# A change to a kernel

A Trainium2 kernel in raw Bass for eight cores. Each change is traced through the code before it is run; then its result is given, and at the end why.

## The inputs

From the reference program:

~~~python
D_MODEL = 1024
BATCH = 8
SEQ = 4096
DEPTH = 1
DEC_BATCH = 8
DEC_SEQ = 64
CHUNK = 64
HEAD_DIM = 64
SSM_WIDTH = D_MODEL // 2
SSM_HEADS = SSM_WIDTH // HEAD_DIM
SSM_GROUPS = 2
D_STATE = 128
CONV_W = 4
CONV_DIM = SSM_WIDTH + 2 * SSM_GROUPS * D_STATE
ATTN_WIDTH = D_MODEL - SSM_WIDTH
ATTN_HEADS = ATTN_WIDTH // HEAD_DIM
KV_HEADS = 2
Q_PER_KV = ATTN_HEADS // KV_HEADS
WINDOW = 128
WIN_CHUNKS = WINDOW // CHUNK
D_FF = 256 * math.ceil(8 * D_MODEL / (3 * 256))
IN_COLS = SSM_WIDTH + CONV_DIM + SSM_HEADS + ATTN_WIDTH + 2 * KV_HEADS * HEAD_DIM
V_COL_START = IN_COLS - KV_HEADS * HEAD_DIM
LN_EPS = 1e-5
RMS_EPS = 1e-5
DEEPNORM_ALPHA = (2.0 * DEPTH) ** 0.25
DEEPNORM_BETA = (8.0 * DEPTH) ** -0.25
def setup_inputs(seed: int = 0) -> dict:
    key = jax.random.key(seed)
    ks = jax.random.split(key, 24)
    f32 = jnp.float32
    def nrm(k, shape, scale):
        return scale * jax.random.normal(k, shape, f32)
    x_prompt = nrm(ks[0], (BATCH, SEQ, D_MODEL), 1.0)
    x_sample = nrm(ks[1], (DEC_BATCH, DEC_SEQ, D_MODEL), 1.0)
    state_conv = nrm(ks[2], (DEPTH, DEC_BATCH, CONV_W - 1, CONV_DIM), 1.0)
    state_ssm = nrm(ks[3], (DEPTH, DEC_BATCH, SSM_HEADS, HEAD_DIM, D_STATE), 0.1)
    cache_k = nrm(ks[4], (DEPTH, DEC_BATCH, WINDOW, KV_HEADS, HEAD_DIM), 1.0)
    cache_v = nrm(ks[5], (DEPTH, DEC_BATCH, WINDOW, KV_HEADS, HEAD_DIM), 1.0)
    w_in = nrm(ks[6], (DEPTH, D_MODEL, IN_COLS), D_MODEL ** -0.5)
    w_in = w_in * jnp.where(jnp.arange(IN_COLS) >= V_COL_START, DEEPNORM_BETA, 1.0).astype(f32)
    conv_w = nrm(ks[7], (DEPTH, CONV_W, CONV_DIM), CONV_W ** -0.5)
    conv_b = nrm(ks[8], (DEPTH, CONV_DIM), 0.01)
    dt0 = jnp.exp(jax.random.uniform(ks[9], (DEPTH, SSM_HEADS), f32, math.log(1e-3), math.log(1e-1)))
    dt_bias = dt0 + jnp.log(-jnp.expm1(-dt0))
    a_log = jnp.log(jax.random.uniform(ks[10], (DEPTH, SSM_HEADS), f32, 1.0, 16.0))
    d_skip = 1.0 + nrm(ks[11], (DEPTH, SSM_HEADS), 0.1)
    ssm_norm_w = 1.0 + nrm(ks[12], (DEPTH, SSM_WIDTH), 0.02)
    attn_sinks = nrm(ks[13], (DEPTH, ATTN_HEADS), 0.5)
    w_out = nrm(ks[14], (DEPTH, D_MODEL, D_MODEL), DEEPNORM_BETA * D_MODEL ** -0.5)
    ln1_g = 1.0 + nrm(ks[15], (DEPTH, D_MODEL), 0.02)
    ln1_b = nrm(ks[16], (DEPTH, D_MODEL), 0.02)
    w_gate = nrm(ks[17], (DEPTH, D_MODEL, D_FF), D_MODEL ** -0.5)
    w_up = nrm(ks[18], (DEPTH, D_MODEL, D_FF), D_MODEL ** -0.5)
    w_down = nrm(ks[19], (DEPTH, D_FF, D_MODEL), DEEPNORM_BETA * D_FF ** -0.5)
    ln2_g = 1.0 + nrm(ks[20], (DEPTH, D_MODEL), 0.02)
    ln2_b = nrm(ks[21], (DEPTH, D_MODEL), 0.02)
    return {'x_prompt': x_prompt, 'x_sample': x_sample, 'state_conv': state_conv, 'state_ssm': state_ssm,
            'cache_k': cache_k, 'cache_v': cache_v, 'w_in': w_in, 'conv_w': conv_w, 'conv_b': conv_b,
            'dt_bias': dt_bias, 'a_log': a_log, 'd_skip': d_skip, 'ssm_norm_w': ssm_norm_w,
            'attn_sinks': attn_sinks, 'w_out': w_out, 'ln1_g': ln1_g, 'ln1_b': ln1_b, 'w_gate': w_gate,
            'w_up': w_up, 'w_down': w_down, 'ln2_g': ln2_g, 'ln2_b': ln2_b}
~~~

## The kernel

This version passes the check below. Parts that the changes do not touch are left out, as marked.

~~~python
import numpy as np
import ml_dtypes
from contextlib import ExitStack
import concourse.bass as bass
import concourse.mybir as mybir
from concourse.bass_utils import run_bass_kernel_spmd
F32 = mybir.dt.float32
BF16 = mybir.dt.bfloat16
F32R = mybir.dt.float32r
AF = mybir.ActivationFunctionType
ALU = mybir.AluOpType
ALPHA = 2.0 ** 0.25
LN_EPS = 1e-5
RMS_EPS = 1e-5
IDF, TRI, MST, ONE, CW, CBI, DTB, ALOG, SNK, TOKM, MHALF = 0, 128, 256, 384, 512, 544, 552, 560, 568, 576, 577
G1C, B1C, DSK, WN, L1G, L1B, L2G, L2B, NCF = 584, 592, 600, 608, 1120, 2144, 3168, 4192, 5216
IDB, BIAS, NCB = 0, 128, 2176
NPC, RING = 43, 6
P_Z, P_Q, P_KV, P_X, P_G, P_D = 0, 2, 4, 5, 9, 31
def interleave(main, side, first=0):
    out, n, done = [], len(main) - first, 0
    for k, item in enumerate(main):
        out.append(item)
        if k >= first:
            due = len(side) * (k - first + 1) // n
            out += side[done:due]
            done = due
    return out + side[done:]
def build(NP=32):
    nc = bass.Bass("TRN2", target_bir_lowering=False)
    TALL = NP * 128
    NT = NP // 4 + 1
    LAST = NT - 1
    NB = [1] + [4] * (NP // 4)
    def g0(t):
        return 4 * t - 3 if t else 0
    def row0(t, b):
        return (4 * (t - 1) + b) * 128
    def din(name, shape, dt=F32):
        return nc.dram_tensor(name, shape, dt, kind="ExternalInput").ap()
    def dout(name, shape, dt=F32):
        return nc.dram_tensor(name, shape, dt, kind="ExternalOutput").ap()
# ... lines 43 to 47 left out
    cf_d = din("cf", [128, NCF])
# ... lines 49 to 63 left out
    wscr = nc.dram_tensor("wscr", [NPC, 128, 2048], BF16, kind="Internal").ap()
    wscr_v = [wscr[i].rearrange("p (k c) -> p k c", c=256) for i in range(NPC)]
    es = ExitStack()
    with es:
        def sb(name, shape, dt=F32):
            return es.enter_context(nc.sbuf_tensor("sb_" + name, shape, dt))
        def sem(name):
            return es.enter_context(nc.semaphore(name))
        cf = sb("cf", [128, NCF])
# ... lines 73 to 76 left out
        slots = [sb(f"slot{i}", [128, 8, 256], BF16) for i in range(RING)]
# ... lines 78 to 80 left out
        xb = hT[:].rearrange("p a b -> p (a b)").rearrange("p (b c) -> p b c", b=4)
# ... lines 82 to 88 left out
        def sample(*dims):
            n, o = int(np.prod(dims)), taken[0]
            taken[0] += n
            ap = free_b[:, o:o + n]
            return ap if len(dims) == 1 else ap.rearrange("p (a b) -> p a b", b=dims[1])
        decay_s = sample(2048).bitcast(F32).rearrange("p (h l) -> p h l", h=8)
        MT_s, xT_s, UPP_s, UQ_s = sample(8, 128), sample(8, 128), sample(8, 128), sample(4, 128)
# ... lines 96 to 99 left out
        UPP = sb("up", [128, 8, 512], BF16)
        UQ = sb("uq", [128, 4, 512], BF16)
        UZ = sb("uz", [128, 4, 512], BF16)
# ... lines 103 to 105 left out
        MT = [pre_ld[:, 1024 + 512 * i:1536 + 512 * i].bitcast(BF16).rearrange("p (h l) -> p h l", h=8)
              for i in range(2)]
        L_t = sb("L", [128, 8, 128])
        L = L_t[:]
# ... lines 110 to 117 left out
        halo = sb("halo", [128, 8, 3], BF16)
        halo_s = sb("halo_s", [128, 8, 3])
        S = sb("S", [128, 512])
        Sbf = sb("Sb", [128, 512], BF16)
        F1 = [sb(f"F1{i}", [128, 512]) for i in range(2)]
        acc = F1
# ... lines 124 to 128 left out
        PT = [xT[:, 2 * i:2 * i + 2, :] for i in range(2)]
# ... lines 130 to 142 left out
        def ln_small(k):
            return {n_: sb(f"{k}_{n_}", [128, w]) for n_, w in (("st", 12), ("mv", 2), ("ve", 1), ("rstd", 1), ("nmr", 1))}
        ln1 = [ln_small(f"l1{i}") for i in range(5)]
        ln2 = [ln_small(f"l2{i}") for i in range(5)]
        def ix(t, b):
            return b if t else 4
        def nd(t):
            return 5 if t == 1 else 4
        def rows(t, b):
            return hb[t % 2][b] if t else hbS
        def cols(b):
            return slice(b * 128, (b + 1) * 128)
        def x_of(t, kc, b):
            return xT[:, kc, cols(b)] if t else xT_s[:, kc, :]
        def up_of(t, c, b):
            return UPP[:, c, cols(b)] if t else UPP_s[:, c, :]
        def pre_of(t):
            return Upre if t else Upre_s
        def decay_of(t):
            return decay if t else decay_s
        def MT_of(t, par):
            return MT[par] if t else MT_s
        def e_of(t, k, b):
            n8 = nd(t if t else 1) * 8
            o = k * n8 + 8 * ix(t, b)
            return edt[:, o:o + 8]
        banks = [es.enter_context(nc.psum_tensor(f"bank{2 * i}", [128, 1024], F32)) for i in range(4)]
        def bank(k):
            return banks[k // 2][:, k % 2 * 512:(k % 2 + 1) * 512]
        def pair(k):
            return banks[k // 2][:]
        def cfc(off, n):
            return cf[:, off:off + n]
# ... lines 176 to 184 left out
            "pe_dn", "pe_ini", "pe_gus", "pe_hts"))
        act_ab, act_tap, act_silu, act_dt, act_edt, act_sb, act_sq, act_n1, act_n2, act_kvo = map(sem, (
            "act_ab", "act_tap", "act_silu", "act_dt", "act_edt", "act_sb", "act_sq", "act_n1", "act_n2", "act_kvo"))
        dve_init, dve_kvh, dve_hal, dve_halo, dve_cv, dve_dt, dve_dtA, dve_cum, dve_L, dve_xdt, dve_xdte, dve_MT = map(
            sem, ("dve_init", "dve_kvh", "dve_hal", "dve_halo", "dve_cv", "dve_dt", "dve_dtA", "dve_cum", "dve_L",
                  "dve_xdt", "dve_xdte", "dve_MT"))
        dve_S, dve_F1, dve_g, dve_gn, dve_den, dve_l1, dve_l2, dve_so, dve_hts, dve_zs = map(sem, (
            "dve_S", "dve_F1", "dve_g", "dve_gn", "dve_den", "dve_l1", "dve_l2", "dve_so", "dve_hts", "dve_zs"))
        pool_rms, pool_l1, pool_l2, pool_h, pool_y = map(sem, (
            "pool_rms", "pool_l1", "pool_l2", "pool_h", "pool_y"))
        d_cf, d_cb, d_halo, d_ini, d_out, d_tok, d_tail, d_so, d_wout, d_wdt = map(sem, (
            "d_cf", "d_cb", "d_halo", "d_ini", "d_out", "d_tok", "d_tail", "d_so", "d_wout", "d_wdt"))
        d_conv = [sem(f"d_conv{i}") for i in range(15)]
        d_first = [sem(f"d_first{i}") for i in range(P_G)]
        d_store = [sem(f"d_store{i}") for i in range(P_G)]
        d_xbs, d_xs, d_ys, d_rows = sem("d_xbs"), sem("d_xs"), sem("d_ys"), sem("d_rows")
# ... lines 201 to 204 left out
        def chunks(w):
            return 8 if w < P_D or (w - P_D) % 3 < 2 else 6
# ... lines 207 to 218 left out
                        if st == "st" and (tt, b) in ((0, 0), (LAST, 3)):
                            s_.append(("so", tt, 0))
                slots_.append(s_)
            return slots_
        def projections(t):
            out = [("kvh", t, 0)]
            tiles = [0, 1] if t == 1 else [t]
            for st, n in (("z", 2), ("q", 2), ("k", 1), ("v", 1), ("kvo", 1), ("hal", 1), ("x", 4)):
                for i in range(n):
                    out += [(st, u, i) for u in tiles if st != "kvo" or u in (0, LAST)]
                if st == "v":
                    out.append(("dt", t, 0))
            return out
        def norm2(t):
            return [(t, b) for b in range(4)] + ([(0, 0)] if t == 1 else [])
        ORDER = [("xb", 0, 0), ("xb", 1, 0), ("ini", 0, 0), ("xt", 0, 0)] + [("xt", 1, c) for c in range(4)]
        left = []
        for t in range(1, NT + 1):
            side = list(left)
            if t > 2:
                for n, (u, b) in enumerate(norm2(t - 2)):
                    side.insert(min(len(side), 2 * n + 1), ("la", u, b))
                side += [("lb", u, b) for u, b in norm2(t - 2)]
            if t > 1:
                side += [("ht", t - 1, c) for c in range(8)]
                if t == 2:
                    side += [("hts", 0, 0), ("ha", 0, 0)]
                side += [("ha", t - 1, 0)]
            proj = projections(t) if t < NT else []
            ORDER += interleave(proj, side, 1) if proj else side
            conv = []
            for u in ([0, 1] if t == 1 else [t] if t < NT else []):
                for c in range(9):
                    conv += [("cv", u, c)] if c < 8 else [("halo", u, 0)]
                    conv += [("cs", u, c - 1)] if c else []
            gu = [("gu", t - 1, i) for i in range(11)] if t > 1 else []
            ORDER += interleave(gu, conv) if gu else conv
            if t + 1 < NT:
                ORDER.append(("xb", t + 1, 0))
            dn = [("dn", t - 1, u) for u in range(4 * nd(t - 1))] if t > 1 else []
            xts = [("xt", t + 1, c) for c in range(4)] if t + 1 < NT else []
# ... lines 260 to 277 left out
            stage_count[item[0]] = stage_count.get(item[0], 0) + 1
            seq[item] = stage_count[item[0]]
        def no(st, t, i=0):
            return seq[(st, t, i)]
        LOADS, load_no, slot_sum = [], {}, []
        for it in range(1, NT + 1):
            for t, ws in ((it, range(P_G)), (it - 1, range(P_G, NPC))):
                if 1 <= t < NT:
                    for w in ws:
                        n = load_no[(t, w)] = len(LOADS)
                        LOADS.append((t, w))
                        slot_sum.append((slot_sum[n - RING] if n >= RING else 0) + 16 * (n >= P_G))
        def group(w):
            return ((w - P_G) // 2, 2) if w < P_D else (11 + (w - P_D) // 3, 3)
        def slot_of(t, w):
            return load_no[(max(t, 1), w)] % RING
        def piece_here(e, t, w):
            n = load_no[(max(t, 1), w)]
            if n < P_G:
                e.wait_ge(d_first[w], 16)
            else:
                e.wait_ge(d_slot[n % RING], slot_sum[n])
        def used(t, w):
            if w < 2:
                return pe_z, no("z", t, w)
            if w < 4:
                return pe_q, 2 * no("q", t, w - 2)
            if w == P_KV:
                if t in (1, LAST):
                    return pe_kvo, 1 if t == 1 else 2
                return pe_v, no("v", t)
            if w < P_G:
                return (pe_tail, 4 + w - P_X + 1) if t == LAST else (pe_x, 2 * no("x", t, w - P_X))
            if w < P_D:
                i, up = (w - P_G) // 2, (w - P_G) % 2
                return (pe_gus, 2 * i + 1 + up) if t == 1 else (pe_gu, 4 * no("gu", t, i) - 1 + up)
            return pe_dn, no("dn", t, (w - P_D) // 3 * nd(t) + nd(t) - 1)
        def kbs(gb):
            return [1] if gb == 1 else [0, 1]
        HN, n = {}, 0
        for st, t, i in ORDER:
# ... lines 319 to 324 left out
        EV, BK = {}, {}
        def ev_part(key, less):
            return EV[key][0], EV[key][1] - less
        def sp_program():
            e = nc.sync
            e.dma_start(out=cb[:], in_=cb_d[:, :]).then_inc(d_cb, 16)
            e.dma_start(out=cf[:, 0:L1G], in_=cf_d[:, 0:L1G]).then_inc(d_cf, 16)
            e.dma_start(out=halo_s[:].rearrange("p a b -> p (a b)"), in_=halo_d[:, :]).then_inc(d_halo, 16)
            e.dma_start(out=kvtok[:, 0:128], in_=ck_d[:, :]).then_inc(d_ini, 16)
            e.dma_start(out=kvtok[:, 128:256], in_=cv_d[:, :]).then_inc(d_ini, 16)
            e.dma_start(out=sbuf_s[:], in_=sinit_d[:, :]).then_inc(d_ini, 16)
            def load(n):
                t, w = LOADS[n]
                e.wait_ge(*used(*LOADS[n - RING]))
                if w < P_G:
                    e.wait_ge(d_store[w], 16)
                elif t == 1:
                    e.wait_ge(d_conv[group(w)[0]], 16 * group(w)[1])
                nk = chunks(w)
                e.dma_start(out=slots[n % RING][:, 0:nk, :], in_=wscr_v[w][:, 0:nk, :]).then_inc(d_slot[n % RING], 16)
            def store(w):
                piece_here(e, 1, w)
                e.dma_start(out=wscr_v[w], in_=slots[w % RING][:]).then_inc(d_store[w], 16)
            def load_x(t):
                for b in range(4):
                    if t >= 3:
                        e.wait_ge(d_y[t % 2][b], 16 * ((t - 1) // 2))
                    r0 = row0(t, b)
                    e.dma_start(out=hb[t % 2][b][:], in_=x_d[r0:r0 + 128, :]).then_inc(d_x[b], 16)
            for w in range(P_G):
                store(w)
            e.dma_start(out=hbS[0:64, :], in_=xs_d[:, :]).then_inc(d_xs, 16)
            load_x(1)
            e.dma_start(out=cf[:, L1G:], in_=cf_d[:, L1G:]).then_inc(d_rows, 16)
            for n in range(P_G, len(LOADS)):
                t, w = LOADS[n]
                if w == P_D and t + 1 < NT:
                    load_x(t + 1)
                load(n)
            e.wait_ge(d_out, 16 * 2)
            e.wait_ge(d_tok, 16 * 4)
            e.wait_ge(d_tail, 16 * 2)
            e.wait_ge(d_so, 16 * 2)
            e.wait_ge(d_ys, 16)
            for j in range(2):
                for b in range(4):
                    e.wait_ge(d_y[j][b], 16 * len(range(2 - j, NT, 2)))
        def pool_program():
            e = nc.gpsimd
            def convert(w):
                n = chunks(w) * 256
                e.dma_start(out=wscr[w][:, 0:n], in_=wp_d[w][:, 0:n]).then_inc(d_conv[group(w)[0]], 16)
            def rsqrt(var, s, mine, n):
                e.tensor_scalar(out=s["ve"][:], in0=var, scalar1=LN_EPS, scalar2=None, op0=ALU.add).then_inc(mine, 1)
                e.wait_ge(mine, n + 1)
                e.tensor_tensor(out=s["rstd"][:], in0=s["ve"][:], in1=mhalf, op=ALU.pow).then_inc(mine, 1)
                e.wait_ge(mine, n + 2)
                e.tensor_scalar(out=s["nmr"][:], in0=s["mv"][:, 0:1], scalar1=s["rstd"][:], scalar2=-1.0, op0=ALU.mult,
                                op1=ALU.mult).then_inc(mine, 1)
            def affine(dst, gcol, bcol, mine, n):
                e.tensor_tensor(out=dst[:], in0=dst[:], in1=cfc(gcol, 1024), op=ALU.mult).then_inc(mine, 1)
                e.wait_ge(mine, n + 1)
                e.tensor_tensor(out=dst[:], in0=dst[:], in1=cfc(bcol, 1024), op=ALU.add).then_inc(mine, 1)
            def load_cast(w):
                n = load_no[(1, w)]
                if n >= RING:
                    e.wait_ge(*used(1, LOADS[n - RING][1]))
                    e.wait_ge(d_store[LOADS[n - RING][1]], 16)
                e.dma_start(out=slots[n % RING][:].rearrange("p k c -> p (k c)"), in_=wp_d[w]).then_inc(d_first[w], 16)
            def load_rows(t):
                for b in range(4):
                    r0 = row0(t, b)
                    e.dma_start(out=xb[:, b, :], in_=x_d[r0:r0 + 128, :]).then_inc(d_xb[b], 16)
            l1n, l2n, hn, yn = [0], [0], [0], [0]
            for st, t, i in ORDER:
                gb = g0(t) + i
                if st == "xb":
                    if t == 0:
                        e.dma_start(out=xb_s[0:64, :], in_=xs_d[:, :]).then_inc(d_xbs, 16)
                        load_cast(0)
                    else:
                        if t > 2:
                            e.wait_ge(pe_gu, 4 * no("gu", t - 2, 10))
                        if t != 2:
                            load_rows(t)
                        if t == 1:
                            for w in range(1, RING):
                                load_cast(w)
                            e.dma_start(out=wdt[:].rearrange("p k c -> p (k c)"), in_=w_dt_d[:, :]).then_inc(d_wdt, 16)
                            for w in range(RING, P_G):
                                load_cast(w)
                            e.dma_start(out=wout[:].rearrange("p k c -> p (k c)"), in_=w_out_d[:, :]).then_inc(d_wout, 16)
                            e.wait_ge(pe_xt, no("xt", 1, 3))
                            load_rows(2)
                            for w in range(P_G, NPC):
                                convert(w)
                elif st == "kvo":
                    e.wait_ge(act_kvo, no("kvo", t))
                    if t == 0:
                        e.dma_start(out=ks_d[0:64, :], in_=ck_d[64:128, :]).then_inc(d_out, 16)
                        e.dma_start(out=vs_d[0:64, :], in_=cv_d[64:128, :]).then_inc(d_out, 16)
                        e.dma_start(out=ks_d[64:128, :], in_=kvtok[0:64, 0:128]).then_inc(d_tok, 16)
                        e.dma_start(out=vs_d[64:128, :], in_=kvtok[0:64, 128:256]).then_inc(d_tok, 16)
# ... lines 428 to 438 left out
                elif st == "oa":
                    e.wait_ge(dve_l1, 3 * no("oa", t, i))
                    rsqrt(ln1[ix(t, i)]["mv"][:, 1:2], ln1[ix(t, i)], pool_l1, l1n[0])
                    l1n[0] += 3
                elif st == "ha":
                    e.wait_ge(*((pe_ht, no("ht", t, 7)) if t else (pe_hts, 1)))
                    if t == 0:
                        e.wait_ge(d_rows, 16)
                    for b in range(NB[t]):
                        affine(rows(t, b), L1G, L1B, pool_h, hn[0])
                        hn[0] += 2
                elif st == "la":
                    e.wait_ge(dve_l2, 3 * no("la", t, i))
                    rsqrt(ln2[ix(t, i)]["mv"][:, 1:2], ln2[ix(t, i)], pool_l2, l2n[0])
                    l2n[0] += 3
# ... lines 454 to 463 left out
        def pe_program():
            e = nc.tensor
            def claim(ks, key, n=1):
                for k in ks:
                    if released[k]:
                        e.wait_ge(*released[k])
                emptied[ks[0]] += n
                for k in ks:
                    released[k] = (evac[ks[0]], emptied[ks[0]])
                EV[key], BK[key] = released[ks[0]], ks[0]
                return ks[0]
            rot = {"dense": 0, "pair": 0, "ht": 0, "dn": 0, "gu": 0}
            def dense(key, n=1):
                rot["dense"] += 1
                return bank(claim([rot["dense"] % 4], key, n))
            def two(key, n=1, tail_=False):
                rot["pair"] += 1
                k = 2 + 2 * (rot["pair"] % 3) if not tail_ else 4 + 2 * (rot["pair"] % 2)
                return claim([k, k + 1], key, n)
            e.wait_ge(d_cb, 16)
            for st, t, i in ORDER:
                nb, gb = (NB[t] if t < NT else 0), g0(t) + i
                T, par = nb * 128, gb % 2
                if st == "xt":
                    k = two(("xt", t, i))
                    pt = bank(k).bitcast(BF16)
                    if t == 0:
                        e.wait_ge(d_xbs, 16)
                        e.wait_ge(dve_init, 1)
                        for c in range(8):
                            m = e.transpose(pt[:, cols(c)], xb_s[:, cols(c)], ident_b)
# ... lines 495 to 498 left out
                            for b in range(4):
                                m = e.transpose(pt[:, cols(4 * c + b)], xb[:, b, cols(2 * i + c)], ident_b)
                    m.then_inc(pe_xt, 1)
                elif st == "ini":
                    e.wait_ge(d_ini, 48)
                    e.wait_ge(d_cf, 16)
                    pt = bank(two(("ini", 0), 2))
                    e.transpose(pt[:, 0:128], kvtok[:, 0:128], ident_f).then_inc(pe_ini, 1)
                    pt = bank(two(("ini", 1), 2))
                    for c in range(4):
                        m = e.transpose(pt[:, cols(c)], sbuf_s[:, cols(c)], ident_f)
                    m.then_inc(pe_ini, 1)
                elif st == "z":
                    if i == 0:
                        for c in range(nb):
                            e.wait_ge(*EV[("xt", t, c)])
                    piece_here(e, t, P_Z + i)
                    sl = slots[slot_of(t, P_Z + i)]
                    for b in range(0, nb, 2):
                        pt = dense(("z", t, i, b))
                        for bb in range(b, min(b + 2, nb)):
                            for kc in range(8):
                                m = e.matmul(pt[:, (bb - b) * 256:(bb - b + 1) * 256], x_of(t, kc, bb), sl[:, kc, :],
                                             start=kc == 0, stop=kc == 7)
                        m.then_inc(pe_z if b + 2 >= nb else pe_zh, 1)
                elif st in ("q", "x"):
                    w = (P_Q if st == "q" else P_X) + i
                    piece_here(e, t, w)
                    sl = slots[slot_of(t, w)]
                    for cc in range(2):
                        pt = dense((st, t, 2 * i + cc))
                        for kc in range(8):
                            m = e.matmul(pt[:, 0:T], sl[:, kc, cols(cc)], xT[:, kc, :] if t else xT_s[:, kc, :],
                                         start=kc == 0, stop=kc == 7)
# ... lines 533 to 567 left out
                elif st == "dtb":
# ... lines 569 to 572 left out
                    e.matmul(bank(k)[:, 0:n8], tri_f, d2, start=True, stop=True)
                    e.matmul(bank(k)[:, n8:2 * n8], ones_f, d2, start=True, stop=True).then_inc(pe_cum, 1)
                elif st == "sc":
                    b, g = i // 2, i % 2
                    gb = g0(t) + b
                    if b == 0:
                        e.wait_ge(dve_kvh, t + 1)
                        e.wait_ge(*EV[("k", t)])
                        for f in (2, 3):
                            e.wait_ge(*EV[("q", t, f)])
                    k = two(("sc", t, i))
                    for kb in kbs(gb):
                        pt = bank(k + kb)
# ... lines 586 to 605 left out
                elif st == "fa":
                    if i == 0:
                        e.wait_ge(act_silu, no("cs", max(t, 1), 7))
                    k = two(("fa", t, i), 3)
                    for c in range(4):
# ... lines 611 to 624 left out
                elif st == "ya":
# ... lines 626 to 634 left out
                    else:
                        e.wait_ge(*EV[("ini", 1)])
                    for g in range(2):
                        m = e.matmul(bank(k + 1)[:, g * 256:(g + 1) * 256], up_of(t, 6 + g, i),
# ... lines 639 to 648 left out
                elif st == "so":
                    e.wait_ge(*EV[("st", t, nb - 1)])
                    k = two(("so", t))
                    for c in range(4):
# ... lines 653 to 716 left out
                elif st == "dn":
                    dq, b = i // nd(t), i % nd(t)
                    if i == 0:
                        e.wait_ge(*EV[("gu", t, 21, 1)])
                        if t == 1:
                            e.wait_ge(*EV[("gus", 10)])
# ... lines 723 to 734 left out
        def act_program():
# ... lines 736 to 739 left out
            for st, t, i in ORDER:
                nb, gb = (NB[t] if t < NT else 0), g0(t) + i
                T, par = nb * 128, gb % 2
                if st == "xt" and i % 2 == 0:
                    e.wait_ge(pe_xt, no("xt", t, i))
                    pt = bank(BK[("xt", t, i)]).bitcast(BF16)
                    if t == 0:
                        e.copy(out=xT_s[:].rearrange("p c t -> p (c t)"), in_=pt).then_inc(EV[("xt", t, i)][0], 1)
                    else:
                        e.copy(out=xT[:, 2 * i:2 * i + 2, :].rearrange("p c t -> p (c t)"), in_=pt).then_inc(
                            EV[("xt", t, i)][0], 1)
                elif st == "ini":
                    e.wait_ge(*ev_part(("ini", 1), 1))
                    e.copy(out=Sbf[:], in_=bank(BK[("ini", 1)])).then_inc(EV[("ini", 1)][0], 1)
                elif st == "z":
                    if i == 0 and t > 1:
                        e.wait_ge(dve_g, g0(t))
                    for b in range(0, nb, 2):
                        nn = min(2, nb - b)
# ... lines 759 to 770 left out
                elif st == "q":
                    e.wait_ge(pe_q, 2 * no("q", t, i) - 1)
                    e.copy(out=UQ[:, 2 * i, :] if t else UQ_s[:, 2 * i, :],
                           in_=bank(BK[("q", t, 2 * i)])[:, 0:T]).then_inc(EV[("q", t, 2 * i)][0], 1)
                elif st == "k":
                    e.wait_ge(pe_k, no("k", t))
                    e.wait_ge(dve_kvh, t + 1)
                    for g in range(2):
                        gs = slice(g * 64, (g + 1) * 64)
                        e.copy(out=kT[gs, g, 128:640] if t else kT_s[gs, g, 128:256],
                               in_=bank(BK[("k", t)])[gs, 0:T]).then_inc(EV[("k", t)][0], 1)
                elif st == "kvo":
                    if t:
                        e.wait_ge(d_tok, 32)
                    else:
                        e.wait_ge(dve_kvh, 1)
                    e.wait_ge(pe_kvo, no("kvo", t))
                    e.copy(out=kvtok[:], in_=bank(BK[("kvo", t)])[:, 0:256]).then_inc(EV[("kvo", t)][0], 1)
                    e.wait_ge(*EV[("kvo", t)])
                    e.nop().then_inc(act_kvo, 1)
                elif st == "x":
                    if i == 0:
# ... lines 793 to 796 left out
                    if t in (0, LAST):
                        p0, tl = (96, tail) if t else (32, tail_s)
                        if t and i == 0:
                            e.wait_ge(dve_g, g0(t))
                        e.wait_ge(pe_tail, (4 if t else 0) + i + 1)
                        e.copy(out=tl[p0:p0 + 32, i * 256:(i + 1) * 256],
                               in_=bank(BK[("tail", t, i)])[p0:p0 + 32, 0:256]).then_inc(EV[("tail", t, i)][0], 1)
                        if i == 3:
                            e.wait_ge(*EV[("tail", t, i)])
                            e.dma_start(out=(convp_d if t else convs_d)[:, :],
                                        in_=tl[125:128, :] if t else tl[61:64, :]).then_inc(d_tail, 16)
                elif st == "cv":
                    a = i % 2
                    if i >= 2:
                        e.wait_ge(act_silu, no("cs", t, i - 2))
                    elif t == 1:
                        e.wait_ge(act_silu, no("cs", 0, 6 + i))
                    elif t > 1 and i == 0:
                        e.wait_ge(dve_gn, 2 * g0(t))
                    e.wait_ge(*EV[("x", t, i)])
                    e.activation(out=acc[a][:, 0:T], in_=pre_of(t)[:, i, 0:T], func=AF.Identity,
                                 bias=cf[:, CBI + i:CBI + i + 1],
                                 scale=cf[:, CW + i * 4:CW + i * 4 + 1]).then_inc(act_tap, 1)
                elif st == "cs":
                    e.wait_ge(dve_cv, 3 * no("cv", t, i))
                    if i == 0 and t > 1:
                        e.wait_ge(pe_st, g0(t))
                    e.activation(out=UPP[:, i, :] if t else UPP_s[:, i, :], in_=acc[i % 2][:, 0:T],
                                 func=AF.Silu).then_inc(act_silu, 1)
                elif st == "dta":
                    n = no("dta", t)
                    e.wait_ge(dve_dt, 3 * n - 2)
                    e.activation(out=dtl[:, 0:nd(t), :], in_=dtw[:, 0:nd(t), :], func=AF.Exp,
                                 scale=-1.0).then_inc(act_dt, 1)
# ... lines 831 to 863 left out
                elif st == "st" and t or st == "so":
                    if st == "so":
                        e.wait_ge(dve_so, no("so", t))
                        e.dma_start(out=(ssmp_d if t else ssms_d)[:, :], in_=sbuf_s[:]).then_inc(d_so, 16)
                        if t:
# ... lines 869 to 871 left out
                    else:
                        e.wait_ge(dve_zs, 1)
                    e.wait_ge(pe_ya, gb + 1)
                    e.copy(out=Sbf[:], in_=S[:]).then_inc(act_sb, 1)
                elif st == "bb":
                    e.wait_ge(dve_g, gb + 1)
                    if gb > 1:
                        e.wait_ge(pool_rms, 2 * (gb - 1))
# ... lines 880 to 899 left out
                elif st == "gu":
                    for jj in range(2):
                        j = 2 * i + jj
                        e.wait_ge(pe_gu, 4 * no("gu", t, i) - 3 + 2 * jj)
                        if j >= 2:
                            e.wait_ge(*EV[("gu", t, j - 2, 1)])
                        else:
                            e.wait_ge(dve_g, g0(t + 1))
                            if t + 1 == LAST and j == 0:
                                e.wait_ge(d_tail, 32)
                        e.activation(out=sg[jj], in_=bank(BK[("gu", t, j, 0)]), func=AF.Silu).then_inc(
                            EV[("gu", t, j, 0)][0], 1)
                    if t == 1:
# ... lines 913 to 922 left out
        def dve_program():
# ... lines 924 to 934 left out
            e.memset(kT_s[:], 0.0)
            e.drain().then_inc(dve_init, 1)
            h3 = lambda x_: x_.rearrange("p (h d) -> p h d", h=8)
            l1n, l2n = [0], [0]
            def stats(src, s, mine, n):
                for hh in range(2):
                    e.bn_stats(out=s["st"][:, hh * 6:(hh + 1) * 6], in_=src[:, hh * 512:(hh + 1) * 512]).then_inc(mine, 1)
                e.wait_ge(mine, n + 2)
                e.bn_aggr(out=s["mv"][:], in_=s["st"][:]).then_inc(mine, 1)
            for st, t, i in ORDER:
                nb, gb = (NB[t] if t < NT else 0), g0(t) + i
                T, par = nb * 128, gb % 2
                if st == "xt" and i % 2 == 1:
                    e.wait_ge(pe_xt, no("xt", t, i))
                    e.tensor_copy(out=xT[:, 2 * i:2 * i + 2, :].rearrange("p c t -> p (c t)"),
                                  in_=bank(BK[("xt", t, i)]).bitcast(BF16)).then_inc(EV[("xt", t, i)][0], 1)
                elif st == "kvh":
                    if t > 1:
                        e.wait_ge(pe_pv, g0(t))
                        e.tensor_copy(out=kT[:, :, 0:128], in_=kT[:, :, 512:640])
                        e.tensor_copy(out=Vt[:, 0, :, 0:64], in_=Vt[:, 4, :, 0:64])
                    e.drain().then_inc(dve_kvh, 1)
                elif st == "ini":
                    e.wait_ge(pe_ini, 1)
                    for g in range(2):
                        gs = slice(g * 64, (g + 1) * 64)
                        e.tensor_copy(out=kT_s[gs, g, 0:128],
                                      in_=bank(BK[("ini", 0)])[gs, 0:128]).then_inc(EV[("ini", 0)][0], 1)
                    e.tensor_copy(out=Vt_s[:, 0, :, 0:64], in_=kvtok[:, 128:256].rearrange("p (g d) -> p g d", g=2))
                    e.wait_ge(pe_ini, 2)
                    e.tensor_copy(out=S[:], in_=bank(BK[("ini", 1)])).then_inc(EV[("ini", 1)][0], 1)
                    e.drain().then_inc(dve_kvh, 1)
                elif st == "q":
                    f = 2 * i + 1
                    e.wait_ge(pe_q, 2 * no("q", t, i))
                    e.tensor_copy(out=UQ[:, f, :] if t else UQ_s[:, f, :], in_=bank(BK[("q", t, f)])[:, 0:T]).then_inc(
                        EV[("q", t, f)][0], 1)
                elif st == "v":
# ... lines 973 to 976 left out
                elif st == "dt":
# ... lines 978 to 981 left out
                    e.tensor_tensor(out=dtpre[:, 0:n_, :],
                                    in0=bank(BK[("dt", t)])[:, 0:n_ * 8].rearrange("p (b h) -> p b h", h=8),
                                    in1=cfc(DTB, 8).unsqueeze(1).broadcast_to([128, n_, 8]),
                                    op=ALU.add).then_inc(EV[("dt", t)][0], 1)
                    e.wait_ge(*EV[("dt", t)])
                    e.scalar_tensor_tensor(out=dtw[:, 0:n_, :], in0=dtpre[:, 0:n_, :], scalar=-1.0,
                                           in1=dtpre[:, 0:n_, :], op0=ALU.mult, op1=ALU.max).then_inc(dve_dt, 1)
                elif st == "hal":
                    if t == 0:
                        e.wait_ge(d_halo, 16)
                    if t > 1:
                        e.wait_ge(pe_ya, g0(t))
                    e.tensor_copy(out=pre_of(t)[:, :, 0:3], in_=halo[:] if t else halo_s[:]).then_inc(dve_hal, 1)
                elif st == "x":
                    e.wait_ge(pe_x, 2 * no("x", t, i))
                    e.tensor_copy(out=pre_of(t)[:, 2 * i + 1, 3:3 + T],
                                  in_=bank(BK[("x", t, 2 * i + 1)])[:, 0:T]).then_inc(EV[("x", t, 2 * i + 1)][0], 1)
                elif st == "cv":
                    n, a = 3 * (no("cv", t, i) - 1), i % 2
                    e.wait_ge(act_tap, no("cv", t, i))
                    for k in range(1, 4):
                        if k > 1:
                            e.wait_ge(dve_cv, n + k - 1)
                        e.scalar_tensor_tensor(out=acc[a][:, 0:T], in0=pre_of(t)[:, i, k:k + T],
                                               scalar=cf[:, CW + i * 4 + k:CW + i * 4 + k + 1], in1=acc[a][:, 0:T],
                                               op0=ALU.mult, op1=ALU.add).then_inc(dve_cv, 1)
                elif st == "halo":
                    if 0 < t < LAST:
                        e.tensor_copy(out=halo[:], in_=Upre[:, :, T:T + 3]).then_inc(dve_halo, 1)
                    else:
                        e.nop().then_inc(dve_halo, 1)
# ... lines 1013 to 1096 left out
                    e.tensor_tensor(out=S[:], in0=bank(BK[("st", t, i)]), in1=S[:], op=ALU.add).then_inc(
                        EV[("st", t, i)][0], 1)
# ... lines 1099 to 1167 left out
                        e.tensor_tensor(out=act_b[:, j, :], in0=sg[jj], in1=bank(BK[("gu", t, j, 1)]),
                                        op=ALU.mult).then_inc(EV[("gu", t, j, 1)][0], 1)
# ... lines 1170 to 1195 left out
    cf = np.zeros((128, NCF), np.float32)
# ... lines 1197 to 1225 left out
    def cut(a):
        return a.reshape(-1, 128, 256).transpose(1, 0, 2).reshape(128, -1)
# ... lines 1228 to 1241 left out
_NC_CACHE = {}
def _run(NP, x_prompt, x_sample, state_conv, state_ssm, cache_k, cache_v, w_in, conv_w, conv_b, dt_bias,
# ... lines 1244 to 1246 left out
    cf, cb = _consts()
# ... lines 1248 to 1279 left out
    R = res.results
    def ssm(a):
        return np.asarray(a, f).reshape(128, 4, 128).transpose(1, 0, 2).reshape(8, 64, 128)
# ... lines 1283 to 1293 left out
def kernel(**inputs):
    inputs = {k: np.asarray(v) for k, v in inputs.items()}
    NP = inputs["x_prompt"].shape[1] // 128
    return _run(NP, **inputs)
~~~

## The check

Each version is built for the chip and then run in the instruction-level simulator with its race detector on. The run must end, and the outputs must be finite and agree with the reference within bounds. A version can fail by a data race, a semaphore race, a deadlock, NaN or inf, wrong values, a read of memory that it has not written, or a refusal by the build. The simulator fills memory that was never written with NaN and refuses most reads of bytes that still belong to an earlier tile. The race detector takes semaphore waits and drains, with what follows from them, as order. Queue order serves between TensorE's matmuls and transposes, except in the row-tile case below; on another engine it does not order a compute instruction's write after an earlier compute instruction's read, whatever the distance. It also counts as data races, when nothing orders them, two engines on one PSUM bank and 32-partition quadrant, reads included; two matmuls from different row tiles of one tiling mode into one bank and quadrant; and two Pool instructions in which different Q7 cores both read or both write the same 16 partitions, the cores being counted from each operand's start partition. A wait on an engine's compute instruction covers its earlier compute instructions. Most reads of SBUF or PSUM bytes last written under another tensor's name are refused, padding included.

## Change 1, to the kernel above

~~~diff
--- before.py
+++ after.py
@@ -17,6 +17,7 @@
 IDB, BIAS, NCB = 0, 128, 2176
 NPC, RING = 43, 6
 P_Z, P_Q, P_KV, P_X, P_G, P_D = 0, 2, 4, 5, 9, 31
+FIRST = (5, 6, 7, 8, 4, 2, 3, 0, 1)
 def interleave(main, side, first=0):
     out, n, done = [], len(main) - first, 0
     for k, item in enumerate(main):
@@ -188,8 +189,8 @@
         dve_init, dve_kvh, dve_hal, dve_halo, dve_cv, dve_dt, dve_dtA, dve_cum, dve_L, dve_xdt, dve_xdte, dve_MT = map(
             sem, ("dve_init", "dve_kvh", "dve_hal", "dve_halo", "dve_cv", "dve_dt", "dve_dtA", "dve_cum", "dve_L",
                   "dve_xdt", "dve_xdte", "dve_MT"))
-        dve_S, dve_F1, dve_g, dve_gn, dve_den, dve_l1, dve_l2, dve_so, dve_hts, dve_zs = map(sem, (
-            "dve_S", "dve_F1", "dve_g", "dve_gn", "dve_den", "dve_l1", "dve_l2", "dve_so", "dve_hts", "dve_zs"))
+        dve_S, dve_F1, dve_g, dve_gn, dve_den, dve_l1, dve_l2, dve_so, dve_hts, dve_zs, dve_ini = map(sem, (
+            "dve_S", "dve_F1", "dve_g", "dve_gn", "dve_den", "dve_l1", "dve_l2", "dve_so", "dve_hts", "dve_zs", "dve_ini"))
         pool_rms, pool_l1, pool_l2, pool_h, pool_y = map(sem, (
             "pool_rms", "pool_l1", "pool_l2", "pool_h", "pool_y"))
         d_cf, d_cb, d_halo, d_ini, d_out, d_tok, d_tail, d_so, d_wout, d_wdt = map(sem, (
@@ -222,16 +223,29 @@
             return slots_
         def projections(t):
             out = [("kvh", t, 0)]
-            tiles = [0, 1] if t == 1 else [t]
-            for st, n in (("z", 2), ("q", 2), ("k", 1), ("v", 1), ("kvo", 1), ("hal", 1), ("x", 4)):
+            for st, n in (("z", 2), ("q", 2), ("k", 1), ("v", 1), ("dt", 1), ("kvo", 1), ("hal", 1), ("x", 4)):
+                if st != "kvo" or t == LAST:
+                    out += [(st, t, i) for i in range(n)]
+            return out
+        def first_projections():
+            out = [("kvh", 1, 0), ("hal", 0, 0), ("hal", 1, 0)]
+            before_ = []
+            for i in range(4):
+                out += [("x", 0, i), ("x", 1, i)]
+                for u in (0, 1):
+                    for c in (2 * i, 2 * i + 1):
+                        out += [("cv", u, c)] + [("cs",) + p for p in before_]
+                        before_ = [(u, c)]
+            out += [("halo", 0, 0), ("halo", 1, 0)] + [("cs",) + p for p in before_]
+            for st, n in (("k", 1), ("v", 1), ("dt", 1), ("kvo", 1), ("q", 2), ("z", 2)):
                 for i in range(n):
-                    out += [(st, u, i) for u in tiles if st != "kvo" or u in (0, LAST)]
-                if st == "v":
-                    out.append(("dt", t, 0))
+                    out += [(st, u, i) for u in (0, 1) if (st, u) not in (("kvo", 1), ("dt", 0))]
+                if st == "dt":
+                    out.append(("ini", 0, 0))
             return out
         def norm2(t):
             return [(t, b) for b in range(4)] + ([(0, 0)] if t == 1 else [])
-        ORDER = [("xb", 0, 0), ("xb", 1, 0), ("ini", 0, 0), ("xt", 0, 0)] + [("xt", 1, c) for c in range(4)]
+        ORDER = [("xb", 0, 0), ("xb", 1, 0), ("xt", 0, 0)] + [("xt", 1, c) for c in range(4)]
         left = []
         for t in range(1, NT + 1):
             side = list(left)
@@ -244,13 +258,13 @@
                 if t == 2:
                     side += [("hts", 0, 0), ("ha", 0, 0)]
                 side += [("ha", t - 1, 0)]
-            proj = projections(t) if t < NT else []
+            proj = first_projections() if t == 1 else projections(t) if t < NT else []
             ORDER += interleave(proj, side, 1) if proj else side
             conv = []
-            for u in ([0, 1] if t == 1 else [t] if t < NT else []):
+            if 1 < t < NT:
                 for c in range(9):
-                    conv += [("cv", u, c)] if c < 8 else [("halo", u, 0)]
-                    conv += [("cs", u, c - 1)] if c else []
+                    conv += [("cv", t, c)] if c < 8 else [("halo", t, 0)]
+                    conv += [("cs", t, c - 1)] if c else []
             gu = [("gu", t - 1, i) for i in range(11)] if t > 1 else []
             ORDER += interleave(gu, conv) if gu else conv
             if t + 1 < NT:
@@ -281,20 +295,20 @@
             return seq[(st, t, i)]
         LOADS, load_no, slot_sum = [], {}, []
         for it in range(1, NT + 1):
-            for t, ws in ((it, range(P_G)), (it - 1, range(P_G, NPC))):
+            for t, ws in ((it, range(P_G) if it > 1 else FIRST), (it - 1, range(P_G, NPC))):
                 if 1 <= t < NT:
                     for w in ws:
                         n = load_no[(t, w)] = len(LOADS)
                         LOADS.append((t, w))
-                        slot_sum.append((slot_sum[n - RING] if n >= RING else 0) + 16 * (n >= P_G))
+                        slot_sum.append((slot_sum[n - RING] if n >= RING else 0) + 16 * (n >= P_G + RING))
         def group(w):
             return ((w - P_G) // 2, 2) if w < P_D else (11 + (w - P_D) // 3, 3)
         def slot_of(t, w):
             return load_no[(max(t, 1), w)] % RING
         def piece_here(e, t, w):
             n = load_no[(max(t, 1), w)]
-            if n < P_G:
-                e.wait_ge(d_first[w], 16)
+            if n < P_G + RING:
+                e.wait_ge(d_first[w], 16 if n < P_G else 32)
             else:
                 e.wait_ge(d_slot[n % RING], slot_sum[n])
         def used(t, w):
@@ -344,20 +358,21 @@
                 e.dma_start(out=slots[n % RING][:, 0:nk, :], in_=wscr_v[w][:, 0:nk, :]).then_inc(d_slot[n % RING], 16)
             def store(w):
                 piece_here(e, 1, w)
-                e.dma_start(out=wscr_v[w], in_=slots[w % RING][:]).then_inc(d_store[w], 16)
+                e.dma_start(out=wscr_v[w], in_=slots[slot_of(1, w)][:]).then_inc(d_store[w], 16)
             def load_x(t):
                 for b in range(4):
                     if t >= 3:
                         e.wait_ge(d_y[t % 2][b], 16 * ((t - 1) // 2))
                     r0 = row0(t, b)
                     e.dma_start(out=hb[t % 2][b][:], in_=x_d[r0:r0 + 128, :]).then_inc(d_x[b], 16)
-            for w in range(P_G):
+            for w in FIRST:
                 store(w)
             e.dma_start(out=hbS[0:64, :], in_=xs_d[:, :]).then_inc(d_xs, 16)
             load_x(1)
-            e.dma_start(out=cf[:, L1G:], in_=cf_d[:, L1G:]).then_inc(d_rows, 16)
-            for n in range(P_G, len(LOADS)):
+            for n in range(P_G + RING, len(LOADS)):
                 t, w = LOADS[n]
+                if (t, w) == (1, P_G + 4):
+                    e.dma_start(out=cf[:, L1G:], in_=cf_d[:, L1G:]).then_inc(d_rows, 16)
                 if w == P_D and t + 1 < NT:
                     load_x(t + 1)
                 load(n)
@@ -391,6 +406,12 @@
                     e.wait_ge(*used(1, LOADS[n - RING][1]))
                     e.wait_ge(d_store[LOADS[n - RING][1]], 16)
                 e.dma_start(out=slots[n % RING][:].rearrange("p k c -> p (k c)"), in_=wp_d[w]).then_inc(d_first[w], 16)
+            def load_again(n):
+                w, old = LOADS[n][1], LOADS[n - RING][1]
+                e.wait_ge(*used(1, old))
+                e.wait_ge(d_store[old], 16)
+                e.wait_ge(d_store[w], 16)
+                e.dma_start(out=slots[n % RING][:], in_=wscr_v[w]).then_inc(d_first[w], 16)
             def load_rows(t):
                 for b in range(4):
                     r0 = row0(t, b)
@@ -401,23 +422,30 @@
                 if st == "xb":
                     if t == 0:
                         e.dma_start(out=xb_s[0:64, :], in_=xs_d[:, :]).then_inc(d_xbs, 16)
-                        load_cast(0)
+                        load_cast(FIRST[0])
                     else:
                         if t > 2:
                             e.wait_ge(pe_gu, 4 * no("gu", t - 2, 10))
                         if t != 2:
                             load_rows(t)
                         if t == 1:
-                            for w in range(1, RING):
+                            for w in FIRST[1:RING]:
                                 load_cast(w)
                             e.dma_start(out=wdt[:].rearrange("p k c -> p (k c)"), in_=w_dt_d[:, :]).then_inc(d_wdt, 16)
-                            for w in range(RING, P_G):
+                            for w in FIRST[RING:]:
                                 load_cast(w)
                             e.dma_start(out=wout[:].rearrange("p k c -> p (k c)"), in_=w_out_d[:, :]).then_inc(d_wout, 16)
                             e.wait_ge(pe_xt, no("xt", 1, 3))
                             load_rows(2)
-                            for w in range(P_G, NPC):
+                            for w in range(P_G, P_G + 10):
                                 convert(w)
+                            for n in range(P_G, P_G + RING):
+                                load_again(n)
+                            for w in range(P_G + 10, P_D):
+                                convert(w)
+                elif st == "gu" and t == 1:
+                    for w in range(P_D + i, P_D + i + 1) if i < 10 else range(P_D + 10, NPC):
+                        convert(w)
                 elif st == "kvo":
                     e.wait_ge(act_kvo, no("kvo", t))
                     if t == 0:
@@ -502,14 +530,14 @@
                 elif st == "ini":
                     e.wait_ge(d_ini, 48)
                     e.wait_ge(d_cf, 16)
-                    pt = bank(two(("ini", 0), 2))
+                    pt = bank(two(("ini", 0), 2, True))
                     e.transpose(pt[:, 0:128], kvtok[:, 0:128], ident_f).then_inc(pe_ini, 1)
-                    pt = bank(two(("ini", 1), 2))
+                    pt = bank(two(("ini", 1), 2, True))
                     for c in range(4):
                         m = e.transpose(pt[:, cols(c)], sbuf_s[:, cols(c)], ident_f)
                     m.then_inc(pe_ini, 1)
                 elif st == "z":
-                    if i == 0:
+                    if i == 0 and t > 1:
                         for c in range(nb):
                             e.wait_ge(*EV[("xt", t, c)])
                     piece_here(e, t, P_Z + i)
@@ -523,6 +551,9 @@
                         m.then_inc(pe_z if b + 2 >= nb else pe_zh, 1)
                 elif st in ("q", "x"):
                     w = (P_Q if st == "q" else P_X) + i
+                    if st == "x" and i == 0 and t < 2:
+                        for c in range(nb):
+                            e.wait_ge(*EV[("xt", t, c)])
                     piece_here(e, t, w)
                     sl = slots[slot_of(t, w)]
                     for cc in range(2):
@@ -576,7 +607,7 @@
                     b, g = i // 2, i % 2
                     gb = g0(t) + b
                     if b == 0:
-                        e.wait_ge(dve_kvh, t + 1)
+                        e.wait_ge(*((dve_kvh, t) if t else (dve_ini, 1)))
                         e.wait_ge(*EV[("k", t)])
                         for f in (2, 3):
                             e.wait_ge(*EV[("q", t, f)])
@@ -774,7 +805,7 @@
                            in_=bank(BK[("q", t, 2 * i)])[:, 0:T]).then_inc(EV[("q", t, 2 * i)][0], 1)
                 elif st == "k":
                     e.wait_ge(pe_k, no("k", t))
-                    e.wait_ge(dve_kvh, t + 1)
+                    e.wait_ge(*((dve_kvh, t) if t else (dve_init, 1)))
                     for g in range(2):
                         gs = slice(g * 64, (g + 1) * 64)
                         e.copy(out=kT[gs, g, 128:640] if t else kT_s[gs, g, 128:256],
@@ -783,7 +814,7 @@
                     if t:
                         e.wait_ge(d_tok, 32)
                     else:
-                        e.wait_ge(dve_kvh, 1)
+                        e.wait_ge(dve_ini, 1)
                     e.wait_ge(pe_kvo, no("kvo", t))
                     e.copy(out=kvtok[:], in_=bank(BK[("kvo", t)])[:, 0:256]).then_inc(EV[("kvo", t)][0], 1)
                     e.wait_ge(*EV[("kvo", t)])
@@ -806,12 +837,11 @@
                             e.dma_start(out=(convp_d if t else convs_d)[:, :],
                                         in_=tl[125:128, :] if t else tl[61:64, :]).then_inc(d_tail, 16)
                 elif st == "cv":
-                    a = i % 2
-                    if i >= 2:
-                        e.wait_ge(act_silu, no("cs", t, i - 2))
-                    elif t == 1:
-                        e.wait_ge(act_silu, no("cs", 0, 6 + i))
-                    elif t > 1 and i == 0:
+                    n = no("cv", t, i)
+                    a = (n - 1) % 2
+                    if n > 2:
+                        e.wait_ge(act_silu, n - 2)
+                    if t > 1 and i == 0:
                         e.wait_ge(dve_gn, 2 * g0(t))
                     e.wait_ge(*EV[("x", t, i)])
                     e.activation(out=acc[a][:, 0:T], in_=pre_of(t)[:, i, 0:T], func=AF.Identity,
@@ -821,7 +851,7 @@
                     e.wait_ge(dve_cv, 3 * no("cv", t, i))
                     if i == 0 and t > 1:
                         e.wait_ge(pe_st, g0(t))
-                    e.activation(out=UPP[:, i, :] if t else UPP_s[:, i, :], in_=acc[i % 2][:, 0:T],
+                    e.activation(out=UPP[:, i, :] if t else UPP_s[:, i, :], in_=acc[(no("cs", t, i) - 1) % 2][:, 0:T],
                                  func=AF.Silu).then_inc(act_silu, 1)
                 elif st == "dta":
                     n = no("dta", t)
@@ -963,7 +993,7 @@
                     e.tensor_copy(out=Vt_s[:, 0, :, 0:64], in_=kvtok[:, 128:256].rearrange("p (g d) -> p g d", g=2))
                     e.wait_ge(pe_ini, 2)
                     e.tensor_copy(out=S[:], in_=bank(BK[("ini", 1)])).then_inc(EV[("ini", 1)][0], 1)
-                    e.drain().then_inc(dve_kvh, 1)
+                    e.drain().then_inc(dve_ini, 1)
                 elif st == "q":
                     f = 2 * i + 1
                     e.wait_ge(pe_q, 2 * no("q", t, i))
@@ -997,7 +1027,7 @@
                     e.tensor_copy(out=pre_of(t)[:, 2 * i + 1, 3:3 + T],
                                   in_=bank(BK[("x", t, 2 * i + 1)])[:, 0:T]).then_inc(EV[("x", t, 2 * i + 1)][0], 1)
                 elif st == "cv":
-                    n, a = 3 * (no("cv", t, i) - 1), i % 2
+                    n, a = 3 * (no("cv", t, i) - 1), (no("cv", t, i) - 1) % 2
                     e.wait_ge(act_tap, no("cv", t, i))
                     for k in range(1, 4):
                         if k > 1:
~~~

### Trace

1. The hunks in order.
   - `FIRST = (5,6,7,8,4,2,3,0,1)`: new load order of the first nine pieces.
   - `dve_ini`: new semaphore.
   - `projections` keeps only t>1. `first_projections` puts hal, x and the convolution of tiles 0 and 1 first, then k, v, dt, `ini`, kvo, q, z.
   - `ORDER`: `ini` leaves the head, and the t=1 conv block goes.
   - `LOADS`/`slot_sum`/`piece_here`: loads 9 to 14 are counted on `d_first` at 32.
   - SP: stores follow `FIRST`, loads start at 15, and the `cf[:, L1G:]` DMA moves to before (1,13).
   - Pool: `load_again`, split converts, and converts of the down pieces at `gu` of tile 1.
   - PE: `ini` uses pairs 4/6, the xt waits move from z to x, and `sc` has new waits.
   - ACT: k, kvo, cv and cs waits, and acc parity by count.
   - DVE: `dve_ini` and acc parity.

2. Do loads 9 to 14 index `d_first` out of range? For it=1 the t=0 half is skipped, so n=0..8 are (1,5),(1,6),(1,7),(1,8),(1,4),(1,2),(1,3),(1,0),(1,1). For it=2, n=9..17 are (2,0)..(2,8), and n=18 is (1,9). So loads 9 to 14 have w=0..5, inside nine semaphores.

3. Slots. `load_cast` n=6 (w=3, slot 0) waits `used(1,5)`, which is `pe_x` at 2·no(x,1,0)=4, and `d_store[5]`. n=7 and n=8 wait on 6 and 7. `load_again(9)` overwrites slot 3 (piece 8): `pe_x` 16 and `d_store[8]`. n=10 takes slot 4 (KV): `pe_kvo` 1, and kvo 0 follows k and v of both tiles. n=11 and 12 wait on q pieces 2 and 3; n=13 and 14 on z pieces 0 and 1. Tile 1 follows tile 0 for each i, so each wait covers both readers. The store reads `slots[slot_of(1, w)]`, the slot that was loaded.

4. Can two increments of `d_first[w]` mix? The second DMA waits `d_store[w]`, and that store waited for `d_first[w]` at 16. The first DMA is therefore complete, so 32 means the second has landed. The same wait covers the DRAM read of `wscr_v[w]`. The Trainium skill's DMA page asks for exactly this full-count wait between dependent DMAs.

5. `slot_sum`: n=15 gives slot 3 the value 16, and it is the first SP load on `d_slot[3]`. n=21 gives 32. This agrees with the SP loop from `P_G + RING`.

6. Does Pool block on itself? It now stays inside ("xb",1,0) until `pe_z` of z(1,1). PE needs for that Pool's x rows, nine casts and `wdt` (all issued earlier), `dve_init`, cb/cf/ini from SP, and evacuations by ACT and DVE. Pool's part of kvo 0 only issues output DMAs, and its `d_tok` is awaited at `LAST`. No PE item up to z waits on Pool work from `load_again` on in the printed lines.

7. Late rows DMA: SP must pass load 21, (1,12), which waits `used(2,6)`, meaning x(2,1). Pool waits `d_rows` at ("ha",0,0). `projections(2)` has 13 items, and x1 is index 10. After it at most 10·L//12 side items are out; with L≥11 the ha 0 item, at index L-2, is not among them. So x(2,1) precedes ha 0 in ORDER. Loads 18 to 21 also need `d_conv[0]` and `d_conv[1]`, issued within xb 1. No cycle.

8. Converts: pieces 9..18, then 19..30, then 31..40 at gu i=0..9 and 41, 42 at i=10. That is all 34 pieces once. SP load (1,31) needs `d_conv[11]` at 48, given at gu(1,2); Pool has no PE gu wait before that, and xb 3 comes after gu 10. Group 14 (40,41,42) is complete at i=10. No hang.

9. Convolution counts. The order is cv(0,0); cv(0,1), cs(0,0); cv(1,0), cs(0,1); cv(1,1), cs(1,0); and so on to cs(1,7). The n-th cs belongs to the n-th cv, so (n-1)%2 agrees on ACT and DVE. cv n=3 reuses acc 0 and waits `act_silu` 1, cs(0,0), which ACT queued earlier. The last, n=16, waits 14. For t=2, n=17 gives a=0 and waits 15 and `dve_gn`. `fa` waits cs(1,7), the 16th. Conv inputs: cv waits EV of x, and x now waits EV of xt.

10. halo: ("halo",1,0) follows cv(1,7), whose `act_tap` wait implies EV of x(1,7); ACT wrote the even chunks earlier, so Upre is complete. The halo columns are read by ACT cv(0,0); ACT's hal wait would stand in the left-out lines 793 to 796 of the `x` item, and hal 0 and 1 keep their order before x, so such counts stay right.

11. `dve_kvh` now reaches t at kvh(t), and the printed `sc` and `k` waits use t. For tile 0, `k` waits `dve_init` (the kT_s memset) and writes columns 128:256, while ini writes 0:128. `sc` waits `dve_ini`, set by a drain after kT_s, Vt_s and S. kvo overwrites kvtok after `dve_ini`; DVE waited `pe_ini` before that drain, so both readers are done.

12. PSUM of ini: `two(..., 2, True)` picks 4 or 6, claimed through `released` like every bank, so earlier tail users are waited for. ini 1 is read by DVE, then by ACT after `ev_part(...,1)`: no two engines on one bank at once. The dense banks 0 to 3 are untouched.

13. Who waits for `cf` before cv? Formerly PE's `d_cf` wait in ini could reach ACT and DVE through evacuations; now cv reads CBI and CW before ini. An own wait of ACT would stand in lines 736 to 739, and of DVE in 924 to 934, both left out. If ACT has one, DVE's cv is covered through `act_tap`. This stays open on unseen lines; no printed line shows a fault.

14. Aliases: UPP_s and xT_s are distinct `sample` ranges of free_b. A possible overlay of xb_s is read by the xt 0 transposes, finished before cs through EV of xt and x. xT is overwritten for tile 2 after `pe_xt` of xt(2), which covers PE's earlier z reads.

15. Nothing printed fails. The riskiest new access is `load_again` into slots 3, 4, 5, 0, 1, 2, closed by `e.wait_ge(*used(1, old))` and the two `d_store` waits. The remaining doubt is the unseen `d_cf` wait of ACT, which would show as a data race. The forecast is a pass.

Verdict before the run: it passes the check (chance of passing: 79 in 100).

### Result

The version passed the check. It also gave the right result on a Trainium2 chip.

## Why change 1 passed

A near version failed with a data race:

~~~text
RaceCondition: Single-core race (core 0)
READ(sb_xT) without proper synchronization with prior op WRITE(sb_xT) which is Activation instruction #5, but this READ is only synchronized with Activation instructions through #4.
Prior Instruction I-15284 : ACT TensorCopy out=[dt.bfloat16@sb_xT_set+2048:[[4096, 128], [1, 1024]]] in=[dt.bfloat16@bank4_set:[[2048, 128], [1, 1024]]]  update:S[bank4_emptied]++1
Current Instruction I-138 :  PE Matmult out=[dt.float32@bank0_set:[[1024, 128], [1, 512]]] in=[dt.bfloat16@sb_xT_set+2048:[[4096, 128], [1, 512]], dt.bfloat16@sb_slot0_set+1024:[[2048, 128], [1, 128]]] start_tensor_calc=False stop_tensor_calc=False tile_size=(128, 128) tile_position=(0, 0) 
~~~

From that version to this one (the hunks that bear on the fault; 6 others are left out):

~~~diff
--- before.py
+++ after.py
@@ -531,12 +531,12 @@
                     e.wait_ge(d_ini, 48)
                     e.wait_ge(d_cf, 16)
-                    pt = bank(two(("ini", 0), 2))
+                    pt = bank(two(("ini", 0), 2, True))
                     e.transpose(pt[:, 0:128], kvtok[:, 0:128], ident_f).then_inc(pe_ini, 1)
-                    pt = bank(two(("ini", 1), 2))
+                    pt = bank(two(("ini", 1), 2, True))
                     for c in range(4):
                         m = e.transpose(pt[:, cols(c)], sbuf_s[:, cols(c)], ident_f)
                     m.then_inc(pe_ini, 1)
                 elif st == "z":
-                    if i == 0:
+                    if i == 0 and t > 1:
                         for c in range(nb):
                             e.wait_ge(*EV[("xt", t, c)])
@@ -552,4 +552,7 @@
                 elif st in ("q", "x"):
                     w = (P_Q if st == "q" else P_X) + i
+                    if st == "x" and i == 0 and t < 2:
+                        for c in range(nb):
+                            e.wait_ge(*EV[("xt", t, c)])
                     piece_here(e, t, w)
                     sl = slots[slot_of(t, w)]
~~~

The near version broke because x had moved ahead of z without the waits on `xt`. In the kernel before the change z came first, and its waits on all `xt` evacuations covered the q, k, v and x matmuls behind it. `first_projections` puts x first. The near version kept the waits under z's `if i == 0:`, so x ran before them.

The message fits this pair. ACT copies `bank4` to `sb_xT` at 2048, which is `xt(1,2)`: `4 * 512 = 2048`. PE reads `sb_xT_set+2048` with slot 0 at 1024, which is kc=4 of `x(1,0)`, cc=0. Pair claims order some evacuations by chance: rotation gives 4, 6, 2, 4, 6, so `xt(1,3)` waits for `xt(1,0)`. Nothing on PE's side waits for `xt(1,2)`, hence "only synchronized with Activation instructions through #4" (that #4 is `xt(1,0)` is likely).

This version closes it with `if st == "x" and i == 0 and t < 2:` and `e.wait_ge(*EV[("xt", t, c)])`. Later z reads follow on PE, and for t > 1 z is again first and still waits.

The rule is the check's and the message's, and the Trainium skill agrees: engines are ordered only by semaphores.

The trace in hindsight. The forecast was right. Step 9 holds the deciding fact, "x now waits EV of xt", but in half a sentence; step 15 instead ranked `load_again` riskiest. Step 1 noted the move from z to x, and no step checked that z may drop its wait. It may: x precedes z on PE for tiles 0 and 1.

One entry of step 1 is wrong: it lists `cs` waits among the changes, but in `cs` only the index of `acc` changed, and its wait on `dve_cv` is as before. The recounts hold: `pe_x` 4 and 16, load 21 as (1,12), 34 converts, 16 convolution counts.

Steps 10, 13 and 14 rested on left-out lines or on a "possible overlay". The pass shows no race there under the checker, so step 13's `d_cf` doubt is settled for it; the chip gave the right result.

To carry over. When a reordering makes another stage the first reader of a buffer, check that the waits for the writer move to that stage, for every chunk, and that the old holder of the waits still follows it on the same engine.
